# Hybrid state-space and short-convolution block with adaptive norms and MLP

A Trainium2 kernel in Tile, and a series of changes to it. Each change is traced through the code, then its result is given.

The kernel walks a list of matmul windows; window n loads weights ahead, evacuates the PSUM tile of window n - 1, splits the weights of window n + 2 into F32R high and low parts, and issues its products in four quarters. After each quarter `run` calls the functions that `at` stored under `4 * w + q`, and these carry parts of the convolution and of the norms, the chunked scan, the sample-state update and the state output DMAs. Activations live in 63 SBUF slots of tag "act", window sums, window 2's apart, in two PSUM slots of tag "mm", and short results in four PSUM slots of tag "aux". TensorE does products and transposes, ScalarE and VectorE evacuate and compute, GpSimd masks, and SyncE issues most DMAs. Tile derives the waits between engines from which tile each instruction reads and writes.

## The inputs

The reference program's inputs, by name, type and shape:

~~~text
x_prompt: float32 [1, 512, 1024]
x_sample: float32 [8, 1, 1024]
c_prompt: float32 [1, 1024]
c_sample: float32 [8, 1024]
state_shortconv: float32 [1, 8, 2, 1024]
state_ssm_conv: float32 [1, 8, 3, 3072]
state_ssm: float32 [1, 8, 32, 64, 128]
w_ada: float32 [1, 1024, 6144]
b_ada: float32 [1, 6144]
norm1_g: float32 [1, 1024]
w_in: float32 [1, 1024, 10272]
conv_a_w: float32 [1, 3, 1024]
w_a_out: float32 [1, 1024, 1024]
conv_b_w: float32 [1, 4, 3072]
conv_b_b: float32 [1, 3072]
dt_bias: float32 [1, 32]
a_log: float32 [1, 32]
d_skip: float32 [1, 32]
ssm_norm_g: float32 [1, 2048]
w_b_out: float32 [1, 2048, 1024]
w_o: float32 [1, 1024, 1024]
norm2_g: float32 [1, 1024]
w_mlp1: float32 [1, 1024, 4096]
w_mlp2: float32 [1, 4096, 1024]
norm_f_g: float32 [1024]
~~~

## The kernel

This version passes the check below.

~~~python
from contextlib import ExitStack
import concourse.bass as bass
import concourse.tile as tile
from concourse import mybir
from concourse._compat import with_exitstack
from concourse.masks import make_identity, make_upper_triangular
F32 = mybir.dt.float32
F32R = mybir.dt.float32r
BF16 = mybir.dt.bfloat16
AF = mybir.ActivationFunctionType
ALU = mybir.AluOpType
AX = mybir.AxisListType
PSUM = bass.MemoryType.PSUM
DRAM = bass.MemoryType.DRAM
P = 128
D = 1024
KT = D // P
NP = 512
NS = 8
T = NP + NS
TH = T // 2
NC = NP // P
NPAIR = 16
NXB = 24
NFF = 32
SLOT = 532
NSLOT = 63
EPS = 1e-6
C_B, C_C, C_H, C_Z, C_X = 0, 1024, 2048, 3072, 5120
C_DT, C_GA, C_GB = 8192, 8224, 9248
@with_exitstack
def tile_hybrid_step(
    ctx: ExitStack,
    tc: tile.TileContext,
    x_prompt, x_sample, c_prompt, c_sample, state_shortconv, state_ssm_conv, state_ssm,
    w_ada, b_ada, norm1_g, w_in, conv_a_w, w_a_out, conv_b_w, conv_b_b, dt_bias, a_log,
    d_skip, ssm_norm_g, w_b_out, w_o, norm2_g, w_mlp1, w_mlp2, norm_f_g,
    y_prompt, y_sample, nsc_prompt, nbc_prompt, nss_prompt, nsc_sample, nbc_sample, nss_sample,
):
    nc = tc.nc
    x_prompt, x_sample = x_prompt[0], x_sample.rearrange("b l d -> (b l) d")
    w_ada, w_in, w_a_out, w_b_out = w_ada[0], w_in[0], w_a_out[0], w_b_out[0]
    w_o, w_mlp1, w_mlp2 = w_o[0], w_mlp1[0], w_mlp2[0]
    V, S, G, PE, SY = nc.vector, nc.scalar, nc.gpsimd, nc.tensor, nc.sync
    cp = ctx.enter_context(tc.tile_pool(name="cp", bufs=1))
    wp = ctx.enter_context(tc.tile_pool(name="wp", bufs=3))
    ap = ctx.enter_context(tc.tile_pool(name="ap", bufs=NSLOT))
    sp = ctx.enter_context(tc.tile_pool(name="sp", bufs=4))
    pp = ctx.enter_context(tc.tile_pool(name="pp", bufs=2, space=PSUM))
    dp = ctx.enter_context(tc.tile_pool(name="dp", bufs=1, space=DRAM))
    ctx.enter_context(tc.manual_schedule(engines={
        mybir.EngineType.PE, mybir.EngineType.Activation, mybir.EngineType.DVE, mybir.EngineType.SP,
        mybir.EngineType.Pool}))
    uid = [0]
    def nm(s):
        uid[0] += 1
        return f"{s}_{uid[0]}"
    def const(shape, name, dtype=F32):
        return cp.tile(shape, dtype, name=name, tag=name)
    def act(name, dtype=F32):
        return ap.tile([P, SLOT], dtype, name=nm(name), tag="act", bufs=NSLOT)
    def pre(name):
        return ap.tile([P, SLOT], F32, name=nm(name), tag="pre", bufs=3)
    def small(shape, name):
        return sp.tile(shape, F32, name=nm(name), tag="small", bufs=4)
    def aux(name):
        return pp.tile([P, 512], F32, name=nm(name), tag="aux", bufs=4)
    def mmtile(name):
        return pp.tile([P, 2, 512], F32, name=nm(name), tag="mm", bufs=2)
    def halves(ap_):
        return ap_.rearrange("p (h c) -> p h c", h=2)
    def chunks(ap_):
        return ap_.rearrange("p (c q) -> p c q", c=NC)
    def tt(out, in0, in1, op):
        V.tensor_tensor(out=out, in0=in0, in1=in1, op=op)
    def stt(out, in0, scalar, in1, op0=ALU.mult, op1=ALU.add):
        V.scalar_tensor_tensor(out=out, in0=in0, scalar=scalar, in1=in1, op0=op0, op1=op1)
    def ts_(out, in0, s1, s2=None, op0=ALU.mult, op1=ALU.add):
        if s2 is None:
            V.tensor_scalar(out=out, in0=in0, scalar1=s1, scalar2=None, op0=op0)
        else:
            V.tensor_scalar(out=out, in0=in0, scalar1=s1, scalar2=s2, op0=op0, op1=op1)
    def a_copy(out, in_, func=AF.Copy, **kw):
        S.activation(out=out, in_=in_, func=func, **kw)
    def mm(out, lhsT, rhs, start=True, stop=True):
        PE.matmul(out, lhsT=lhsT, rhs=rhs, start=start, stop=stop)
    xa = {}
    def load_xa(c, h):
        xa[c, h] = t = act("xa")
        src = x_prompt[c * P:(c + 1) * P] if c < NC else x_sample
        SY.dma_start(out=t[0:P if c < NC else NS, 0:512], in_=src[:, h * 512:(h + 1) * 512])
    for c in range(2):
        load_xa(c, 0)
    cl = wp.tile([P, KT, 256], F32, name="cl", tag="w", bufs=3).rearrange("p k n -> p (k n)")
    SY.dma_start(out=cl[0:1, 0:D], in_=c_prompt)
    SY.dma_start(out=cl[1:9, 0:D], in_=c_sample)
    for c, h in ((2, 0), (3, 0), (4, 0), (4, 1), (0, 1), (1, 1), (2, 1), (3, 1)):
        load_xa(c, h)
    ident = const([P, P], "ident")
    make_identity(nc, ident)
    cT = const([P, KT, 32], "cT")
    ssq = const([P, 5, 2], "ssq")
    G.memset(cT, 0.0)
    G.memset(ssq, 1.0)
    pw0, pw1, pw2 = act("pw"), act("pw"), act("pw")
    p1, p2, sta, stb = pw0[:, 0:P], pw0[:, P:2 * P], pw2[:, 0:P], pw2[:, P:2 * P]
    r0 = 0
    P1 = {}
    for keys, src, n in ((("b_ada",), b_ada[0].rearrange("(n p) -> n p", p=P), 48),
                         (("n1",), norm1_g[0].rearrange("(n p) -> n p", p=P), 8),
                         (("cbb",), conv_b_b[0].rearrange("(n p) -> n p", p=P), 24),
                         (("ca0", "ca1", "ca2"), conv_a_w[0].rearrange("k (n p) -> (k n) p", p=P), 8),
                         (("n2",), norm2_g[0].rearrange("(n p) -> n p", p=P), 8),
                         (("ng",), ssm_norm_g[0].rearrange("(n p) -> n p", p=P), 16)):
        G.dma_start(out=p1[r0:r0 + n * len(keys), :], in_=src)
        for key in keys:
            P1[key] = r0
            r0 += n
    G.dma_start(out=p2[0:96, :], in_=conv_b_w[0].rearrange("k (n p) -> (k n) p", p=P))
    ones = const([P, P], "ones")
    G.memset(ones, 1.0)
    tri = const([P, P], "tri")
    make_upper_triangular(nc, tri, val=1.0, diag=True)
    wdt = act("wdt")[:, 0:256].rearrange("p (k n) -> p k n", n=32)
    G.dma_start(out=wdt, in_=w_in[:, C_DT:C_DT + 32].rearrange("(k p) n -> p k n", p=P))
    bc_rows = state_ssm_conv[0].rearrange("b k (t p) -> (b k t) p", p=P)
    G.dma_start(out=pw1[:, 0:384].rearrange("r (g p) -> r g p", p=P),
                in_=bc_rows[0:384].rearrange("(g r) p -> r g p", r=P))
    G.dma_start(out=pw1[0:120, 384:512], in_=bc_rows[384:504])
    G.dma_start(out=stb[0:72, :], in_=bc_rows[504:576])
    G.dma_start(out=sta, in_=state_shortconv[0].rearrange("b k (t p) -> (b k t) p", p=P))
    bias_h = const([P, 32], "bias_h")
    G.dma_start(out=bias_h, in_=dt_bias.partition_broadcast(P).rearrange("q o h -> q (o h)"))
    alog_h = const([P, 32], "alog_h")
    G.dma_start(out=alog_h, in_=a_log.partition_broadcast(P).rearrange("q o h -> q (o h)"))
    dsk_h = const([P, 32], "dsk_h")
    G.dma_start(out=dsk_h, in_=d_skip.partition_broadcast(P).rearrange("q o h -> q (o h)"))
    dtt = const([P, 5, 32], "dtt")
    G.memset(dtt, 0.0)
    ssf = const([P, 5, KT], "ssf")
    G.memset(ssf, 1.0)
    wd = [act("wd", F32R)[:, 0:512].rearrange("p (k n) -> p k n", n=P) for _ in range(2)]
    for i in range(2):
        G.memset(wd[i].bitcast(F32), 0.0)
    mod = {}
    def load_ada(prms, blk):
        out = []
        for prm in prms:
            c0 = D * prm + 256 * blk
            for i in range(2):
                half = []
                for kh in range(2):
                    t = act("wa")
                    v = t[:, 0:512].rearrange("p (k n) -> p k n", n=P)
                    SY.dma_start(out=v, in_=w_ada[512 * kh:512 * kh + 512, c0 + i * P:c0 + (i + 1) * P]
                                 .rearrange("(k p) n -> p k n", p=P))
                    half.append(v)
                out.append(half)
        return out
    def ada_block(wt, prms, blk, gkey=None):
        ps = aux("pada")
        for k in range(KT):
            for j in range(4):
                mm(ps[32 * j:32 * j + 32, 0:P], cT[:, k, :], wt[j][k // 4][:, k % 4, :], k == 0, k == KT - 1)
        ms = sp.tile([P, P], F32, name=nm("ms"), tag="ms", bufs=2)
        a_copy(ms, ps[:, 0:P])
        def rest():
            ps2 = aux("padt")
            PE.transpose(ps2[:, 0:P], ms, ident)
            view = ps2[:, 0:P].rearrange("p (j r) -> p j r", j=4)
            for i, prm in enumerate(prms):
                m = const([P, 2, 9], f"mod_{prm}_{blk}")
                tt(m, view[:, 2 * i:2 * i + 2, 0:9],
                   par("b_ada", 8 * prm + 2 * blk, 2).unsqueeze(2).to_broadcast([P, 2, 9]), ALU.add)
                if gkey and prm in (1, 4):
                    stt(m, m, 1.0, par(gkey, 2 * blk, 2).unsqueeze(2).to_broadcast([P, 2, 9]), ALU.add, ALU.mult)
                mod[prm, blk] = m
        return rest
    def mp(prm, k):
        return mod[prm, k // 2][:, k % 2, 0:1]
    def msm(prm, k):
        return mod[prm, k // 2][:, k % 2, 1:9]
    wins, tiles, splits = [], {}, {}
    hooks, mid, end = {}, 1, 3
    mats = {"in": w_in, "a": w_a_out, "b": w_b_out, "o": w_o, "m1": w_mlp1, "m2": w_mlp2}
    def win(mat, r0, c0, i, xs, evac=None, first=True, last=True, n1=TH):
        wins.append(((mat, r0, c0), i, xs, evac, first, last, n1))
    def load_w(key):
        if key not in tiles:
            mat, r0, c0 = key
            t = wp.tile([P, KT, 256], F32, name=nm("wt"), tag="w", bufs=3)
            SY.dma_start(out=t, in_=mats[mat][r0:r0 + D, c0:c0 + 256].rearrange("(k p) n -> p k n", p=P))
            tiles[key] = t
    def split_w(n):
        key, i = wins[n][0:2]
        src = tiles[key][:, :, i * P:(i + 1) * P]
        hi = wp.tile([P, KT, P], F32R, name=nm("wh"), tag="wh", bufs=3)
        lo = wp.tile([P, KT, P], F32R, name=nm("wl"), tag="wl", bufs=3)
        a_copy(hi, src)
        (G if n < 3 else V).tensor_tensor(out=lo, in0=src, in1=hi.bitcast(F32), op=ALU.subtract)
        splits[n] = (hi, lo)
    def half(ps, h):
        return ps[h] if isinstance(ps, list) else ps[:, h, :]
    def product(ps, n, ks):
        hi, lo = splits[n]
        xs, first, last, n1 = wins[n][2](), *wins[n][4:7]
        for k in ks:
            xh, xl = xs[k]
            for i, (w_, x_) in enumerate(((hi, xh), (hi, xl), (lo, xh))):
                for h in range(2):
                    nh = n1 if h else TH
                    mm(half(ps, h)[:, 0:nh], w_[:, k, :], x_[:, h * TH:h * TH + nh],
                       first and k == 0 and i == 0, last and k == KT - 1 and i == 2)
    def split(v, n=T):
        hi = act("hi", F32R)
        lo = act("lo", F32R)
        a_copy(hi[:, 0:n], v[:, 0:n])
        tt(lo[:, 0:n], v[:, 0:n], hi.bitcast(F32)[:, 0:n], ALU.subtract)
        return hi, lo
    def at(q, w, fn, *args):
        hooks.setdefault(4 * w + q, []).append((fn, args))
    def run(w, q):
        while 4 * w + q in hooks:
            for fn, args in hooks.pop(4 * w + q):
                fn(*args)
    rst = const([P, 11, NXB], "rst")
    xs_all = const([P, NS, NPAIR], "xs_all")
    bexp = const([P, NS, NPAIR], "bexp")
    cexp = const([P, NS, NPAIR], "cexp")
    szs = const([P, NPAIR, NS], "szs")
    mst = const([P, 10, KT], "mst")
    xbc, szt = {}, {}
    ct, btok, cbm = {}, {}, {}
    ys = [None] * NPAIR
    def xbc_evac(ps, w, t):
        raw, cv = act("raw"), act("cv")
        views = ([(halves(raw[:, 0:T]), halves(cv[:, 0:T]), ps[:, :, 0:TH])] if not isinstance(ps, list) else
                 [(raw[:, h * TH:(h + 1) * TH], cv[:, h * TH:(h + 1) * TH], ps[h][:, 0:TH]) for h in range(2)])
        for r_, c_, p_ in views:
            a_copy(r_, p_)
            a_copy(c_, p_, AF.Identity, scale=par2[:, 72 + t:73 + t], bias=par("cbb", t))
        for k in (2, 1, 0):
            stt(cv[:, 3 - k:NP], raw[:, 0:NP - 3 + k], par2[:, 24 * k + t:24 * k + t + 1], cv[:, 3 - k:NP])
        V.tensor_copy(out=rst[:, :, t], in_=raw[:, NP - 3:T])
        xbc[t] = cv
        def finish():
            stt(cv[:, NP:T], raw[:, NP:T], par2[:, 72 + t:73 + t], pb[:, t, :])
            a_copy(cv[:, 0:T], cv[:, 0:T], AF.Silu)
            if t < 16:
                V.tensor_copy(out=xs_all[:, :, t], in_=cv[:, NP:T])
            else:
                g, dst = t % 4, bexp if t < 20 else cexp
                V.tensor_copy(out=dst[:, :, 4 * g:4 * g + 4], in_=cv[:, NP:T].unsqueeze(2).to_broadcast([P, NS, 4]))
        at(end, w + 1, finish)
        if t < 16:
            for d, f in ((3, scan1), (4, scan2), (5, scan3)):
                at(mid, w + d, f, t)
        elif t >= 20:
            at(mid, w + 2, bc_group, t - 20)
    def bc_group(g):
        bt, ct_ = xbc.pop(16 + g), xbc.pop(20 + g)
        pt, pcb = aux("pbt"), aux("pcb")
        for c in range(NC):
            cs = slice(c * P, (c + 1) * P)
            PE.transpose(pt[:, cs], bt[:, cs], ident)
            mm(pcb[:, cs], bt[:, cs], ct_[:, cs])
        btok[g], cbm[g], ct[g] = act("btok"), act("cbm"), ct_
        a_copy(btok[g][:, 0:NP], pt)
        a_copy(cbm[g][:, 0:NP], pcb)
    scan = {}
    def scan_w(j):
        st = scan[j] = {}
        pab = [aux("pab") for _ in range(2)]
        for h in range(2):
            mm(pab[h], selb[:, 2 * j + h:2 * j + h + 1].to_broadcast([96, P]), at3)
        e2 = st["e2"] = act("e2")
        segs = st["seg"] = [act("seg") for _ in range(2)]
        for h in range(2):
            hd, rows, sv = 2 * j + h, slice(64 * h, 64 * h + 64), chunks(segs[h][:, 0:NP])
            tt(sv, chunks(pab[h]), acs[:, :, hd:hd + 1].to_broadcast([P, NC, P]), ALU.subtract)
            G.affine_select(out=sv, in_=sv, pattern=[[0, NC], [1, P]], compare_op=ALU.is_ge, fill=-1e30,
                            base=0, channel_multiplier=-1)
            a_copy(e2[rows, 0:384], pab[h][rows, P:NP], AF.Exp)
        for h in range(2):
            a_copy(segs[h][:, 0:NP], segs[h][:, 0:NP], AF.Exp)
        at(mid, cur[0] + 1, scan_m, j)
    def scan_m(j):
        for seg in scan[j]["seg"]:
            tt(seg[:, 0:NP], seg[:, 0:NP], cbm[j // 4][:, 0:NP], ALU.mult)
    def scan1(j):
        hv, xT_, st = slice(2 * j, 2 * j + 2), xbc[j], scan[j]
        ptx = aux("ptx")
        for c in range(NC):
            PE.transpose(ptx[:, c * P:(c + 1) * P], xT_[:, c * P:(c + 1) * P], ident)
        pv = ptx.rearrange("p (c h e) -> p c h e", c=NC, h=2)
        for key, f in (("xdec", dd), ("xdt", dtt)):
            st[key] = act(key)
            tt(st[key][:, 0:NP].rearrange("p (c h e) -> p c h e", c=NC, h=2), pv,
               f[:, 0:NC, hv].unsqueeze(3).to_broadcast([P, NC, 2, 64]), ALU.mult)
    def scan2(j):
        g, st = j // 4, scan[j]
        pst = aux("pst")
        for c in range(NC):
            cs = slice(c * P, (c + 1) * P)
            mm(pst[:, cs], btok[g][:, cs], st["xdec"][:, cs])
        hc = st["hc"] = act("hc")
        a_copy(hc[:, 0:P], pst[:, 0:P])
        for c in range(1, NC):
            for h in range(2):
                a = c * P + h * 64
                stt(hc[:, a:a + 64], hc[:, a - P:a - P + 64], cd[:, c, 2 * j + h:2 * j + h + 1], pst[:, a:a + 64])
    def scan3(j):
        g, st, xT_, sz = j // 4, scan.pop(j), xbc.pop(j), szt.pop(j)
        hc, e2 = st["hc"], st["e2"]
        pyd, pyo = aux("pyd"), aux("pyo")
        for c in range(NC):
            cs = slice(c * P, (c + 1) * P)
            for h in range(2):
                mm(pyd[64 * h:64 * h + 64, cs], st["xdt"][:, c * P + 64 * h:c * P + 64 * h + 64], st["seg"][h][:, cs])
        for c in range(1, NC):
            cs = slice(c * P, (c + 1) * P)
            mm(pyo[:, cs], hc[:, (c - 1) * P:c * P], ct[g][:, cs])
        PE.transpose(pyo[:, 0:P], hc[:, 3 * P:4 * P], ident)
        y = act("y")
        stt(y[:, 0:NP], xT_[:, 0:NP], dcol[:, j:j + 1], pyd)
        tt(e2[:, 0:384], pyo[:, P:NP], e2[:, 0:384], ALU.mult)
        hf = sp.tile([P, P], F32, name=nm("hf"), tag="hf", bufs=2)
        a_copy(hf, pyo[:, 0:P])
        tt(y[:, P:NP], y[:, P:NP], e2[:, 0:384], ALU.add)
        tt(y[:, 0:NP], y[:, 0:NP], sz[:, 0:NP], ALU.mult)
        ys[j] = y
        at(end, cur[0] + 1, lambda: SY.dma_start(
            out=nss_prompt[0, 0, 2 * j:2 * j + 2].rearrange("h p n -> (h p) n"), in_=hf))
    def z_evac(ps, w, j):
        t = act("sz")
        a_copy(halves(t[:, 0:T]), ps[:, :, 0:TH], AF.Silu)
        V.tensor_copy(out=szs[:, j, :], in_=t[:, NP:T])
        szt[j] = t
    cg, acv, ya, yah = {}, {}, {}, []
    def ac_evac(ps, w, k):
        cg[k] = act("cg")
        a_copy(halves(cg[k][:, 0:T]), ps[:, :, 0:TH])
    def ah_evac(ps, w, k):
        m, cv = act("m"), act("acv")
        tt(halves(m[:, 0:T]), ps[:, :, 0:TH], halves(cg.pop(k)[:, 0:T]), ALU.mult)
        acv[k] = cv
        def finish():
            a_copy(cv[:, 0:NP], m[:, 0:NP], AF.Copy, scale=par("ca2", k))
            for kk in (1, 0):
                stt(cv[:, 2 - kk:NP], m[:, 0:NP - 2 + kk], par(f"ca{kk}", k), cv[:, 2 - kk:NP])
            stt(cv[:, NP:T], m[:, NP:T], par("ca2", k), pa[:, k, :])
            V.tensor_copy(out=mst[:, :, k], in_=m[:, NP - 2:T])
        at(end, w + 1, finish)
    def ab_evac(ps, w, k):
        t = ya[k] = acv.pop(k)
        tt(halves(t[:, 0:T]), ps[:, :, 0:TH], halves(t[:, 0:T]), ALU.mult)
    smp = {}
    st_in = state_ssm[0].rearrange("b (j h) p n -> (b j) (h p n)", h=2)
    st_out = nss_sample[0].rearrange("b (j h) p n -> (b j) (h p n)", h=2)
    def sample_prep():
        swk = act("swk")
        smp["x"], smp["b"], smp["c"], smp["y"] = (swk[:, i * P:(i + 1) * P] for i in range(4))
        smp["dec"] = const([P, 2], "sdec")
        a_copy(smp["dec"], sdt[:, 1, :], AF.Exp)
        pq = aux("pq")
        for i, t in enumerate((xs_all, bexp, cexp)):
            PE.transpose(pq[:, i * P:(i + 1) * P], t.rearrange("p b j -> p (b j)"), ident)
        for h in range(2):
            ts_(smp["x"][:, h * 64:(h + 1) * 64], pq[:, h * 64:(h + 1) * 64], sdt[:, 0, h:h + 1])
        V.tensor_copy(out=smp["b"], in_=pq[:, P:2 * P])
        V.tensor_copy(out=smp["c"], in_=pq[:, 2 * P:3 * P])
    def sample_load(q):
        smp[q] = pre("hn")
        SY.dma_start(out=smp[q][:, 0:512], in_=st_in[:, q * 512:(q + 1) * 512])
    def sample_slice(q):
        hn, t1 = smp.pop(q), act("t1")
        v3 = lambda t: t[:, 0:512].rearrange("p (e n) -> p e n", n=P)
        tt(v3(t1), smp["x"][:, 4 * q:4 * q + 4].unsqueeze(2).to_broadcast([P, 4, P]),
           smp["b"].unsqueeze(1).to_broadcast([P, 4, P]), ALU.mult)
        stt(hn[:, 0:512], hn[:, 0:512], smp["dec"][:, q // 16:q // 16 + 1], t1[:, 0:512])
        tt(v3(t1), v3(hn), smp["c"].unsqueeze(1).to_broadcast([P, 4, P]), ALU.mult)
        V.tensor_reduce(out=smp["y"][:, 4 * q:4 * q + 4], in_=v3(t1), op=ALU.add, axis=AX.X)
        at(end, cur[0] + 1, lambda: SY.dma_start(out=st_out[:, q * 512:(q + 1) * 512], in_=hn[:, 0:512]))
    def sample_out():
        pys = aux("pys")
        PE.transpose(pys[:, 0:P], smp["y"], ident)
        yss, yq = (act("yss")[:, 0:P].rearrange("p (b j) -> p b j", j=NPAIR) for _ in range(2))
        tt(yss, xs_all, dcol.unsqueeze(1).to_broadcast([P, NS, NPAIR]), ALU.mult)
        tt(yss, yss, pys[:, 0:P].rearrange("p (b j) -> p b j", j=NPAIR), ALU.add)
        tt(yss, yss, szs.rearrange("p j b -> p b j"), ALU.mult)
        tt(yq, yss, yss, ALU.mult)
        ysq = small([P, 4, NS], "ysq")
        V.tensor_reduce(out=ysq, in_=yq.rearrange("p b (g j) -> p g b j", g=4), op=ALU.add, axis=AX.X)
        for g in range(4):
            V.tensor_copy(out=grp[g][:, NP:T], in_=ysq[:, g, :])
        for j in range(NPAIR):
            V.tensor_copy(out=ys[j][:, NP:T], in_=yss[:, :, j])
    def conv_states(t0):
        stg = act("stg")
        V.tensor_copy(out=stg[:, 0:88].rearrange("p (r t) -> p r t", t=8), in_=rst[:, :, t0:t0 + 8])
        pr = aux("pr")
        PE.transpose(pr[0:88, 0:P], stg[:, 0:88], ident)
        rt = act("rt")
        a_copy(rt[0:88, 0:P], pr[0:88, 0:P])
        def out():
            for r in range(11):
                dst = nbc_prompt[0, 0, r] if r < 3 else nbc_sample[0, r - 3, 2]
                SY.dma_start(out=dst[t0 * P:(t0 + 8) * P].rearrange("(t p) -> t p", p=P),
                             in_=rt[r * 8:r * 8 + 8, 0:P])
        at(end, cur[0] + 1, out)
    def conv_states_a():
        pr = aux("pr")
        PE.transpose(pr[0:80, 0:P], mst.rearrange("p r t -> p (r t)"), ident)
        rt = act("rt")
        a_copy(rt[0:80, 0:P], pr[0:80, 0:P])
        def out():
            for r in range(10):
                dst = nsc_prompt[0, 0, r] if r < 2 else nsc_sample[0, r - 2, 1]
                SY.dma_start(out=dst.rearrange("(t p) -> t p", p=P), in_=rt[r * 8:r * 8 + 8, 0:P])
            SY.dma_start(out=nbc_sample[0, :, 0:2, :], in_=state_ssm_conv[0, :, 1:3, :])
            SY.dma_start(out=nsc_sample[0, :, 0:1, :], in_=state_shortconv[0, :, 1:2, :])
        at(end, cur[0] + 1, out)
    def rstd_small(v, n, inv, r):
        q = small([P, n], "q")
        ts_(v, v, inv, EPS)
        a_copy(r, v, AF.Sqrt)
        V.reciprocal(out=r, in_=r)
        tt(q, r, r, ALU.mult)
        tt(q, q, v, ALU.mult)
        ts_(q, q, -0.5, 1.5)
        tt(r, r, q, ALU.mult)
    def rstd_rows(sqs, inv, r):
        n, pq, v = len(sqs), aux("pq"), small([P, 5 * len(sqs)], "v")
        V.memset(v, 1.0)
        for i, sq in enumerate(sqs):
            for c in range(5):
                m = P if c < NC else NS
                mm(pq[0:m, c * n + i:c * n + i + 1], sq[:, c * P:c * P + m], ones[:, 0:1])
        V.tensor_copy(out=v[:, 0:NC * n], in_=pq[:, 0:NC * n])
        V.tensor_copy(out=v[0:NS, NC * n:5 * n], in_=pq[0:NS, NC * n:5 * n])
        rstd_small(v, 5 * n, inv, r)
    def spread(r, n, i, out):
        prb, prs = aux("prb"), aux("prs")
        for c in range(NC):
            mm(prb[:, c * P:(c + 1) * P], r[:, c * n + i:c * n + i + 1].to_broadcast([P, P]), ident)
        mm(prs[:, 0:NS], r[0:NS, NC * n + i:NC * n + i + 1].to_broadcast([NS, P]), ident[0:NS, 0:NS])
        a_copy(out[:, 0:NP], prb)
        V.tensor_copy(out=out[:, NP:T], in_=prs[:, 0:NS])
    def add_square(acc, t, first, n=T):
        d = acc if first else act("sqt")
        a_copy(d[:, 0:n], t[:, 0:n], AF.Square)
        if not first:
            tt(acc[:, 0:n], acc[:, 0:n], d[:, 0:n], ALU.add)
    grp = {}
    yn = [None] * NPAIR
    def norm_a(g, i):
        if i == 0:
            grp[g] = act("sq")
        for j in (4 * g + 2 * i, 4 * g + 2 * i + 1):
            add_square(grp[g], ys[j], j == 4 * g, NP)
    rn = const([P, 20], "rn")
    def norm_r():
        rstd_rows([grp[g] for g in range(4)], 1.0 / 512, rn)
    def norm_b(g):
        grp[g] = act("rb")
        spread(rn, 4, g, grp[g])
    def norm_c(g, i):
        for j in (4 * g + 2 * i, 4 * g + 2 * i + 1):
            y = ys[j]
            stt(y[:, 0:T], y[:, 0:T], par("ng", j), grp[g][:, 0:T], ALU.mult, ALU.mult)
            yn[j] = split(y)
    ma, gate, mg = {}, {}, []
    gscr = dp.tile([16, P, T], F32, name="gscr", tag="gscr")
    def g_evac(ps, w, k):
        sg = act("sg")
        a_copy(halves(sg[:, 0:T]), ps[:, :, 0:TH], AF.Sigmoid)
        at(end, w + 1, lambda: SY.dma_start(out=gscr[k], in_=sg[:, 0:T]))
    def load_gate(k):
        gate[k] = pre("sgr")
        SY.dma_start(out=gate[k][:, 0:T], in_=gscr[k])
    def ao_evac(ps, w, k):
        ma[k] = act("ma")
        tt(halves(ma[k][:, 0:T]), ps[:, :, 0:TH], halves(gate.pop(k)[:, 0:T]), ALU.mult)
    def bo_evac(ps, w, k):
        s = act("s")
        tt(halves(s[:, 0:T]), ps[:, :, 0:TH], halves(gate.pop(8 + k)[:, 0:T]), ALU.mult)
        tt(s[:, 0:T], s[:, 0:T], ma.pop(k)[:, 0:T], ALU.add)
        mg.append(split(s))
    x2, u2 = [], []
    sq2 = {}
    def residual(x_, xo, ps, prm, o):
        t = small([P, NS], "rs")
        tt(t, ps[:, 1, NP - TH:TH], msm(prm, o), ALU.mult)
        tt(t, t, xo[:, NP:T], ALU.add)
        stt(halves(x_[:, 0:T]), ps[:, :, 0:TH], mp(prm, o), halves(xo[:, 0:T]))
        V.tensor_copy(out=x_[:, NP:T], in_=t)
    xrs = {}
    def load_x(k):
        xrs[k] = pre("xr")
        SY.dma_start(out=xrs[k][:, 0:T], in_=xscr[k])
    def wo_evac(ps, w, k):
        x_ = act("x2")
        residual(x_, xrs.pop(k), ps, 2, k)
        x2.append(x_)
        v = act("v2")
        ts_(v[:, 0:NP], x_[:, 0:NP], mp(4, k))
        tt(v[:, NP:T], x_[:, NP:T], msm(4, k), ALU.mult)
        V.tensor_copy(out=v[:, T:T + 9], in_=mod[3, k // 2][:, k % 2, :])
        V.memset(v[:, T + 9:SLOT], 0.0)
        u2.append(split(v, SLOT))
        if k == 0:
            sq2[0] = act("sq")
        add_square(sq2[0], x_, k == 0)
    rx = const([P, 5], "rx")
    def norm2_r():
        rstd_rows([sq2[0]], 1.0 / D, rx)
    def norm2_b():
        sq2[1] = act("rb")
        spread(rx, 1, 0, sq2[1])
    hm = []
    def m1_evac(ps, w):
        sh, r = small([P, 9], "sh"), act("relu")
        tt(halves(r[:, 0:T]), ps[:, :, 0:TH], halves(sq2[1][:, 0:T]), ALU.mult)
        V.tensor_copy(out=sh, in_=ps[:, 1, TH:TH + 9])
        tt(r[:, NP:T], r[:, NP:T], sh[:, 1:9], ALU.add)
        a_copy(r[:, 0:NP], r[:, 0:NP], AF.Relu, bias=sh[:, 0:1])
        a_copy(r[:, NP:T], r[:, NP:T], AF.Relu)
        tt(r[:, 0:T], r[:, 0:T], r[:, 0:T], ALU.mult)
        hm.append(split(r))
    gbc = []
    def load_g():
        for h in range(2):
            gbc.append(pre("gbc"))
            SY.dma_start(out=gbc[h][:, 0:512], in_=norm_f_g[h * 512:(h + 1) * 512].partition_broadcast(P))
    yo = [[None, None] for _ in range(5)]
    def m2_evac(ps, w, o, half):
        residual(x2[o], x2[o], ps, 5, o)
        if half:
            if o < KT - 1:
                at(mid, w + 1, finish_tile, o)
            else:
                finish_tile(o)
    def finish_tile(o):
        h, i = o // 4, o % 4
        if i == 0:
            for c in range(5):
                yo[c][h] = act("yo")
        pt, pts = aux("pt"), aux("pts")
        for c in range(NC):
            PE.transpose(pt[:, c * P:(c + 1) * P], x2[o][:, c * P:(c + 1) * P], ident)
        PE.transpose(pts[0:NS, 0:P], x2[o][:, NP:T], ident)
        junk_ = act("junk")
        for c in range(5):
            n = P if c < NC else NS
            src = pt[:, c * P:(c + 1) * P] if c < NC else pts[0:NS, 0:P]
            a_copy(junk_[0:n, 0:P], src, AF.Square, accum_out=ssf[0:n, c, o:o + 1])
            tt(yo[c][h][0:n, i * P:(i + 1) * P], src, gbc[h][0:n, i * P:(i + 1) * P], ALU.mult)
    u = []
    U = lambda: u
    def in_pair(c0, evac, *keys):
        for i in range(2):
            win("in", 0, c0, i, U, lambda ps, w, i=i: evac(ps, w, keys[i]))
    def bc_pairs(g):
        in_pair(C_X + 2048 + g * P, xbc_evac, 16 + g, 17 + g)
        in_pair(C_X + 2560 + g * P, xbc_evac, 20 + g, 21 + g)
    for i in range(8):
        if i % 4 == 0:
            bc_pairs(i // 2)
        for e, table in enumerate((mid, end)):
            at(table, len(wins) + 3, scan_w, 2 * i + e)
        in_pair(C_X + 256 * i, xbc_evac, 2 * i, 2 * i + 1)
        in_pair(C_Z + 256 * i, z_evac, 2 * i, 2 * i + 1)
    W_A = len(wins)
    for q in range(4):
        for c0, evac in ((C_C, ac_evac), (C_H, ah_evac), (C_B, ab_evac)):
            in_pair(c0 + 256 * q, evac, 2 * q, 2 * q + 1)
    W_GA = len(wins)
    for q in range(4):
        in_pair(C_GA + 256 * q, g_evac, 2 * q, 2 * q + 1)
    W_GB = len(wins)
    for q in range(4):
        in_pair(C_GB + 256 * q, g_evac, 8 + 2 * q, 9 + 2 * q)
    W_AO = len(wins)
    for k in range(KT):
        win("a", 0, 256 * (k // 2), k % 2, lambda: yah, lambda ps, w, k=k: ao_evac(ps, w, k))
    W_BO = len(wins)
    for k in range(KT):
        for a in range(2):
            win("b", D * a, 256 * (k // 2), k % 2, lambda a=a: yn[8 * a:8 * a + 8],
                (lambda ps, w, k=k: bo_evac(ps, w, k)) if a else None, a == 0, a == 1)
    W_WO = len(wins)
    for k in range(KT):
        win("o", 0, 256 * (k // 2), k % 2, lambda: mg, lambda ps, w, k=k: wo_evac(ps, w, k))
    W_M = len(wins)
    for hf_ in range(2):
        for q in range(16):
            win("m1", 0, 2048 * hf_ + 256 * (q // 2), q % 2, lambda: u2, m1_evac, n1=SLOT - TH)
        for k in range(KT):
            for a in range(2):
                win("m2", 2048 * hf_ + D * a, 256 * (k // 2), k % 2, lambda a=a, h=hf_: hm[16 * h + 8 * a:16 * h + 8 * a + 8],
                    (lambda ps, w, k=k, h=hf_: m2_evac(ps, w, k, h)) if a else None, a == 0, a == 1)
    NW = len(wins)
    def split_ya(k):
        yah.append(split(ya.pop(k)))
    ada_w = {}
    def ada_load(prms, k):
        ada_w[prms, k] = []
        for prm in prms:
            for i in range(2):
                t = act("wa")
                SY.dma_start(out=t[:, 0:512], in_=w_ada[k * P:(k + 1) * P, D * prm + 512 * i:D * prm + 512 * i + 512])
                ada_w[prms, k].append(t)
    def ada_step(prms, k):
        if k == 0:
            ada_w[prms] = aux("pada")
        ps = ada_w[prms]
        for j, t in enumerate(ada_w.pop((prms, k))):
            mm(ps[32 * j:32 * j + 32, :], cT[:, k, :], t[:, 0:512], k == 0, k == KT - 1)
        if k == KT - 1:
            ms = act("ms")
            a_copy(ms[:, 0:512], ps)
            at(mid, cur[0] + 1, ada_finish, prms, ms)
    def ada_finish(prms, ms):
        ps = aux("padt")
        for s4 in range(4):
            PE.transpose(ps[:, s4 * P:(s4 + 1) * P], ms[:, s4 * P:(s4 + 1) * P], ident)
        view = ps.rearrange("p (s j r) -> p j s r", s=4, j=4)
        for i, prm in enumerate(prms):
            m = const([P, KT, 9], f"mod_{prm}")
            tt(m.rearrange("p (j s) r -> p j s r", s=4), view[:, 2 * i:2 * i + 2, :, 0:9],
               par("b_ada", 8 * prm, 8).rearrange("p (j s) -> p j s", s=4).unsqueeze(3).to_broadcast([P, 2, 4, 9]),
               ALU.add)
            if prm == 4:
                stt(m, m, 1.0, par("n2", 0, 8).unsqueeze(2).to_broadcast([P, KT, 9]), ALU.add, ALU.mult)
            for b in range(4):
                mod[prm, b] = m[:, 2 * b:2 * b + 2, :]
    for d, prms in ((2, (2, 4)), (12, (3, 5))):
        for k in range(KT):
            at(end, W_A + d + k - 2, ada_load, prms, k)
            at(mid, W_A + d + k, ada_step, prms, k)
    at(mid, W_A + 1, sample_prep)
    for q in range(32):
        w = W_A + 2 + q
        at(end, w - 1, sample_load, q)
        at(end, w, sample_slice, q)
    W_S = W_A + 2 + 32
    at(mid, W_S, sample_out)
    for i in range(3):
        at(mid, W_GA + 2 * i + 2, conv_states, 8 * i)
    at(mid, W_AO, conv_states_a)
    for k in range(KT):
        at(end, W_GB + k - 1, split_ya, k)
        at(end, W_AO + k - 2, load_gate, k)
        at(end, W_BO + 2 * k - 1, load_gate, 8 + k)
    for g, w in enumerate((W_GB + 4, W_GB + 7, W_AO + 2, W_AO + 4)):
        for i in range(2):
            at(end, W_GA + 2 * g + i, norm_a, g, i)
            at(end, w + i, norm_c, g, i)
        at(mid, w, norm_b, g)
    at(mid, W_GB + 3, norm_r)
    for k in range(KT):
        at(end, W_WO - 2 + k, load_x, k)
    at(mid, W_M, norm2_r)
    at(end, W_M, norm2_b)
    at(end, W_M + 4, load_g)
    cur = [0]
    firsts = {}
    for n, wn in enumerate(wins):
        firsts.setdefault(wn[0], n)
    load_order = sorted(firsts, key=lambda k: firsts[k])
    state = {"load": 0, "split": 0}
    def loads_to(n):
        while state["load"] < len(load_order) and firsts[load_order[state["load"]]] <= n:
            load_w(load_order[state["load"]])
            state["load"] += 1
    def splits_to(n):
        while state["split"] < NW and state["split"] <= n:
            split_w(state["split"])
            state["split"] += 1
    A1 = (0, 1)
    loads_to(0)
    ada_w[A1, 0] = load_ada(A1, 0)
    ada_w[A1, 1] = load_ada(A1, 1)
    loads_to(2)
    for b in (2, 3):
        ada_w[A1, b] = load_ada(A1, b)
    loads_to(4)
    dmy = const([P, 1], "dmy")
    junk = pre("junk")
    def x_square(c, h):
        n = P if c < NC else NS
        a_copy(junk[0:n, 0:512], xa[c, h][0:n, 0:512], AF.Square, accum_out=ssq[0:n, c, h:h + 1])
    a_copy(dmy, ident[:, 0:1], AF.Silu)
    for c in range(2):
        x_square(c, 0)
    a_copy(cl[0:9, 0:D], cl[0:9, 0:D], AF.Silu)
    a_copy(dmy, ident[:, 0:1], AF.Sqrt)
    for c, h in ((2, 0), (3, 0), (4, 0), (4, 1), (0, 1), (1, 1), (2, 1), (3, 1)):
        x_square(c, h)
    xT = []
    def x_tile(k):
        px = aux("px")
        for c in range(NC):
            PE.transpose(px[:, c * P:(c + 1) * P], xa[c, k // 4][:, (k % 4) * P:(k % 4 + 1) * P], ident)
        xT.append(act("xT"))
        V.tensor_copy(out=xT[k][:, 0:NP], in_=px)
    par1 = const([P, P], "par1")
    par2 = const([P, 96], "par2")
    xss = const([P, KT, NS], "xss")
    for k in range(4):
        x_tile(k)
    pc = aux("pc")
    for k in range(KT):
        PE.transpose(pc[:, k * 32:k * 32 + 9], cl[0:9, k * P:(k + 1) * P], ident[0:9, 0:9])
    V.tensor_copy(out=cT[:, :, 0:9], in_=pc[:, 0:256].rearrange("p (k r) -> p k r", r=32)[:, :, 0:9])
    pxs = aux("pxs")
    for k in range(KT):
        PE.transpose(pxs[:, k * NS:(k + 1) * NS], xa[4, k // 4][0:NS, (k % 4) * P:(k % 4 + 1) * P],
                     ident[0:NS, 0:NS])
    V.tensor_copy(out=xss, in_=pxs[:, 0:KT * NS].rearrange("p (k n) -> p k n", n=NS))
    for k in range(4, 6):
        x_tile(k)
    def par(key, i, n=1):
        return par1[:, P1[key] + i:P1[key] + i + n]
    ssum = const([P, 5], "ssum")
    tt(ssum, ssq[:, :, 0], ssq[:, :, 1], ALU.add)
    rst1 = const([P, 5], "rst1")
    rstd_small(ssum, 5, 1.0 / D, rst1)
    for k in range(6, KT):
        x_tile(k)
    prb, prs = aux("prb"), aux("prs")
    for c in range(NC):
        mm(prb[:, c * P:(c + 1) * P], rst1[:, c:c + 1].to_broadcast([P, P]), ident)
    mm(prs[:, 0:NS], rst1[0:NS, 4:5].to_broadcast([NS, P]), ident[0:NS, 0:NS])
    rb1 = act("rb1")
    xns = const([P, KT, NS], "xns")
    V.tensor_copy(out=rb1[:, 0:NP], in_=prb)
    tt(xns, xss, prs[:, 0:NS].unsqueeze(1).to_broadcast([P, KT, NS]), ALU.mult)
    for k in range(KT):
        V.tensor_copy(out=xT[k][:, NP:T], in_=xss[:, k, :])
    sel = const([96, 32], "sel")
    selb = const([96, 32], "selb", BF16)
    for q in range(3):
        V.tensor_copy(out=sel[32 * q:32 * q + 32, :], in_=ident[32 * q:32 * q + 32, 32 * q:32 * q + 32])
    V.tensor_copy(out=selb, in_=sel)
    ppar = aux("ppar")
    PE.transpose(ppar[:, 0:P], p1, ident)
    PE.transpose(ppar[:, P:P + 96], p2[0:96, :], ident[0:96, 0:96])
    V.tensor_copy(out=par1, in_=ppar[:, 0:P])
    V.tensor_copy(out=par2, in_=ppar[:, P:P + 96])
    def make_u(b):
        us = small([P, 2, NS], "us")
        tt(us, xns[:, 2 * b:2 * b + 2, :], mod[1, b][:, :, 1:9], ALU.mult)
        tt(us, us, mod[0, b][:, :, 1:9], ALU.add)
        vs = []
        for i in range(2):
            k = 2 * b + i
            v, hi = act("v"), act("hi", F32R)
            stt(v[:, 0:NP], xT[k][:, 0:NP], mp(1, k), rb1[:, 0:NP], ALU.mult, ALU.mult)
            a_copy(hi[:, 0:NP], v[:, 0:NP], AF.Identity, bias=mp(0, k))
            a_copy(hi[:, NP:T], us[:, i, :])
            vs.append((v, hi))
        for i in range(2):
            v, hi = vs[i]
            lo = act("lo", F32R)
            stt(lo[:, 0:NP], v[:, 0:NP], mp(0, 2 * b + i), hi.bitcast(F32)[:, 0:NP], ALU.add, ALU.subtract)
            tt(lo[:, NP:T], us[:, i, :], hi.bitcast(F32)[:, NP:T], ALU.subtract)
            u.append((hi, lo))
    pb = const([P, NXB, NS], "pb")
    pa = const([P, KT, NS], "pa")
    def cached_rows():
        ps, ps1 = aux("pcs"), aux("pcs")
        for g in range(4):
            n = P if g < 3 else 120
            PE.transpose(ps[:, g * P:g * P + n], pw1[0:n, g * P:(g + 1) * P], ident[0:n, 0:n])
        PE.transpose(ps1[:, 0:72], stb[0:72, :], ident[0:72, 0:72])
        PE.transpose(ps1[:, P:2 * P], sta, ident)
        v7 = ps[:, 0:504].rearrange("p (b k t) -> p b k t", k=3, t=NXB)
        v1 = ps1[:, 0:72].rearrange("p (b k t) -> p b k t", b=1, k=3)
        va = ps1[:, P:2 * P].rearrange("p (b k t) -> p b k t", k=2, t=KT)
        pbv, pav = pb.rearrange("p t b -> p b t"), pa.rearrange("p t b -> p b t")
        tmp = act("pbt")[:, 0:NXB * NS].rearrange("p (b t) -> p b t", t=NXB)
        for k in range(3):
            w_ = par2[:, 24 * k:24 * k + 24].unsqueeze(1)
            dst = tmp if k else pbv
            tt(dst[:, 0:7, :], v7[:, :, k, :], w_.to_broadcast([P, 7, NXB]), ALU.mult)
            tt(dst[:, 7:8, :], v1[:, :, k, :], w_, ALU.mult)
            if k:
                tt(pbv, pbv, tmp, ALU.add)
        tt(pbv, pbv, par("cbb", 0, 24).unsqueeze(1).to_broadcast([P, NS, NXB]), ALU.add)
        tmp = tmp[:, :, 0:KT]
        for k in range(2):
            tt(tmp if k else pav, va[:, :, k, :], par(f"ca{k}", 0, 8).unsqueeze(1).to_broadcast([P, NS, KT]), ALU.mult)
        tt(pav, pav, tmp, ALU.add)
    xscr = dp.tile([KT, P, T], F32, name="xscr", tag="xscr")
    start_ps = [mmtile("ps"), mmtile("ps"), [aux("ps") for _ in range(2)]]
    def start_product(n, b):
        product(start_ps[n], n, (2 * b, 2 * b + 1))
    def start_u(b, n):
        splits_to(n)
        ada_block(ada_w.pop((A1, b)), A1, b, "n1")()
        make_u(b)
    def keep_warm(n):
        pw = aux("pw")
        for _ in range(n):
            mm(pw[:, 0:P], ident, ident)
    start_u(0, 1)
    keep_warm(8)
    for n in range(2):
        start_product(n, 0)
    start_u(1, 2)
    start_product(2, 0)
    for n in range(2):
        start_product(n, 1)
    start_u(2, 2)
    start_product(2, 1)
    start_u(3, 2)
    for n in range(3):
        start_product(n, 2)
    cached_rows()
    for n in range(3):
        start_product(n, 3)
    for k in range(KT):
        SY.dma_start(out=xscr[k], in_=xT[k][:, 0:T])
    for i in range(2):
        src = wdt[:, 4 * i:4 * i + 4, :]
        a_copy(wd[i][:, :, 0:32], src)
        tt(wd[i][:, :, 32:64], src, wd[i].bitcast(F32)[:, :, 0:32], ALU.subtract)
    pdt = [aux("pdt") for _ in range(2)]
    for k in range(KT):
        for i in range(2):
            for h in range(2):
                mm(pdt[h][:, 0:TH], wd[k // 4][:, k % 4, :], u[k][i][:, h * TH:(h + 1) * TH],
                   k == 0 and i == 0, k == KT - 1 and i == 1)
    dcol = const([P, NPAIR], "dcol")
    V.tensor_copy(out=dcol[0:64, :], in_=dsk_h[0:64, 0:32:2])
    V.tensor_copy(out=dcol[64:P, :], in_=dsk_h[64:P, 1:32:2])
    NH = 160
    dtf = dtt.rearrange("p c h -> p (c h)")
    da = const([P, 5, 32], "da")
    acs = const([P, NC, 32], "acs")
    dd = const([P, NC, 32], "dd")
    cd = const([P, NC, 32], "cd")
    at3 = const([96, 512], "at3", BF16)
    sdt = const([P, 2, 2], "sdt")
    dsb = act("dsb")
    def dt_a():
        for h in range(2):
            a_copy(dsb[0:64, h * TH:(h + 1) * TH], pdt[h][0:64, 0:TH])
    def dt_b():
        pdd = aux("pdd")
        for c in range(5):
            n = P if c < NC else NS
            mm(pdd[0:n, c * 32:(c + 1) * 32], dsb[0:64, c * P:c * P + n], sel[0:64, :])
        tt(dtt[:, 0:NC, :], pdd[:, 0:P].rearrange("p (c h) -> p c h", h=32),
           bias_h.unsqueeze(1).to_broadcast([P, NC, 32]), ALU.add)
        tt(dtt[0:NS, NC, :], pdd[0:NS, P:NH], bias_h[0:NS, :], ALU.add)
        sm = act("sm")
        e_, s_, q_ = (sm[:, i * NH:(i + 1) * NH] for i in range(3))
        na = const([P, 32], "na")
        smp["na"], smp["e"] = na, e_
        a_copy(e_, dtf, AF.Abs)
        a_copy(e_, e_, AF.Exp, scale=-1.0)
        a_copy(na, alog_h, AF.Exp)
        ts_(s_, e_, 1.0, 2.0)
        V.reciprocal(out=s_, in_=s_)
        ts_(na, na, -1.0)
        gt = G.tensor_tensor
        gt(out=s_, in0=s_, in1=e_, op=ALU.mult)
        gt(out=q_, in0=s_, in1=s_, op=ALU.mult)
        G.tensor_scalar(out=e_, in0=q_, scalar1=2.0 / 17, scalar2=2.0 / 15, op0=ALU.mult, op1=ALU.add)
        for d in (13, 11, 9, 7, 5, 3, 1):
            gt(out=e_, in0=e_, in1=q_, op=ALU.mult)
            G.tensor_scalar(out=e_, in0=e_, scalar1=2.0 / d, scalar2=None, op0=ALU.add)
        gt(out=e_, in0=e_, in1=s_, op=ALU.mult)
    def dt_b2():
        na, e_ = smp.pop("na"), smp.pop("e")
        stt(dtf, dtf, 0.0, e_, ALU.max, ALU.add)
        tt(da, dtt, na.unsqueeze(1).to_broadcast([P, 5, 32]), ALU.mult)
        da3 = act("da3")[:, 0:384].rearrange("p (c r h) -> p c r h", r=3, h=32)
        V.tensor_copy(out=da3, in_=da[:, 0:NC, :].unsqueeze(2).to_broadcast([P, NC, 3, 32]))
        smp["da3"] = da3
        dscr = dp.tile([2, NS, 32], F32, name="dscr", tag="dscr")
        SY.dma_start(out=dscr[0], in_=dtt[0:NS, NC, :])
        SY.dma_start(out=dscr[1], in_=da[0:NS, NC, :])
        for i in range(2):
            SY.dma_start(out=sdt[:, i, :], in_=dscr[i].rearrange("b (j h) -> (b j) h", h=2))
    def dt_c():
        pac, pat3 = aux("pac"), aux("pat3")
        da_ = da[:, 0:NC, :].rearrange("p c h -> p (c h)")
        mm(pac[:, 0:P], tri, da_)
        mm(pac[:, P:2 * P], ones, da_)
        da3 = smp.pop("da3")
        for c in range(NC):
            mm(pat3[0:96, c * P:(c + 1) * P], da3[:, c].rearrange("p r h -> p (r h)"), tri)
        acf, ddf = acs.rearrange("p c h -> p (c h)"), dd.rearrange("p c h -> p (c h)")
        a_copy(acf, pac[:, 0:P])
        tt(ddf, pac[:, P:2 * P], acf, ALU.subtract)
        a_copy(ddf, ddf, AF.Exp)
        tt(ddf, ddf, dtf[:, 0:P], ALU.mult)
        a_copy(cd.rearrange("p c h -> p (c h)"), pac[:, P:2 * P], AF.Exp)
        a0, a1 = (act("a3")[0:96, 0:512] for _ in range(2))
        b0, b1 = (ap.tile([96, 512], BF16, name=nm("b3"), tag="act", bufs=NSLOT) for _ in range(2))
        a_copy(b0, pat3[0:96, :])
        tt(a0, pat3[0:96, :], b0, ALU.subtract)
        a_copy(b1, a0)
        tt(a1, a0, b1, ALU.subtract)
        V.tensor_copy(out=at3[0:32, :], in_=b0[0:32, :])
        V.tensor_copy(out=at3[32:64, :], in_=b1[32:64, :])
        V.tensor_copy(out=at3[64:96, :], in_=a1[64:96, :])
    at(mid, 3, dt_b)
    at(end, 4, dt_b2)
    at(mid, 5, dt_c)
    ps_of = dict(enumerate(start_ps))
    for n in range(2):
        wins[n][3](ps_of.pop(n), n)
        splits_to(3 + n)
    dt_a()
    for n in range(3, NW):
        cur[0] = n
        loads_to(n + 6)
        if wins[n - 1][3]:
            wins[n - 1][3](ps_of.pop(n - 1), n - 1)
        splits_to(n + 2)
        ps_of[n] = mmtile("ps") if wins[n][4] else ps_of.pop(n - 1)
        for q in range(4):
            product(ps_of[n], n, (2 * q, 2 * q + 1))
            for w in ([2, 3] if n == 3 and q == mid else [1, 2, 3] if n == 3 and q == end else [n]):
                run(w, q)
    cur[0] = NW
    wins[NW - 1][3](ps_of.pop(NW - 1), NW - 1)
    for q in range(4):
        run(NW, q)
    V.tensor_reduce(out=ssum, in_=ssf, op=ALU.add, axis=AX.X)
    rf = const([P, 5], "rf")
    rstd_small(ssum, 5, 1.0 / D, rf)
    for c in range(5):
        n = P if c < NC else NS
        for h in range(2):
            t = yo[c][h][0:n, 0:512]
            if h == 0:
                ts_(t, t, rf[0:n, c:c + 1])
            else:
                a_copy(t, t, AF.Copy, scale=rf[0:n, c:c + 1])
            dst = y_prompt[0, c * P:(c + 1) * P] if c < NC else y_sample.rearrange("b l d -> (b l) d")
            (SY if h == 0 else S).dma_start(out=dst[:, h * 512:(h + 1) * 512], in_=t)
_INS = ['x_prompt', 'x_sample', 'c_prompt', 'c_sample', 'state_shortconv', 'state_ssm_conv', 'state_ssm',
        'w_ada', 'b_ada', 'norm1_g', 'w_in', 'conv_a_w', 'w_a_out', 'conv_b_w', 'conv_b_b', 'dt_bias', 'a_log',
        'd_skip', 'ssm_norm_g', 'w_b_out', 'w_o', 'norm2_g', 'w_mlp1', 'w_mlp2', 'norm_f_g']
_OUTS = [((1, 512, 1024), 'float32'), ((8, 1, 1024), 'float32'), ((1, 1, 2, 1024), 'float32'),
         ((1, 1, 3, 3072), 'float32'), ((1, 1, 32, 64, 128), 'float32'), ((1, 8, 2, 1024), 'float32'),
         ((1, 8, 3, 3072), 'float32'), ((1, 8, 32, 64, 128), 'float32')]
def kernel(**inputs):
    import numpy as _np
    import concourse.bacc as _bacc
    import concourse.tile as _tile
    from concourse import mybir as _mybir
    from concourse.bass_utils import run_bass_kernel_spmd as _run
    nc = _bacc.Bacc("TRN2", target_bir_lowering=False, num_devices=1)
    arrays, args = {}, []
    for name in _INS:
        a = _np.ascontiguousarray(inputs[name])
        arrays[f"in_{name}_dram"] = a
        args.append(nc.dram_tensor(f"in_{name}_dram", a.shape, _mybir.dt.from_np(a.dtype), kind="ExternalInput").ap())
    for i, (shape, dtype) in enumerate(_OUTS):
        dt = _mybir.dt.from_np(_np.dtype(dtype))
        args.append(nc.dram_tensor(f"out_{i}_dram", shape, dt, kind="ExternalOutput").ap())
    with _tile.TileContext(nc) as tc:
        tile_hybrid_step(tc, *args)
    r = _run(nc, [arrays], core_ids=[0])
    return tuple(r.results[0][f"out_{i}_dram"] for i in range(len(_OUTS)))
~~~

## The check

Each version is built for the chip and then run in the instruction-level simulator with its race detector on. The run must end, and the outputs must be finite and agree with the reference within bounds. A version can fail by a data race (a PSUM bank conflict among them), a semaphore race, a deadlock, NaN or inf, wrong values, a read of memory that it has not written, or a refusal by the build. The simulator fills memory that was never written with NaN and refuses most reads of bytes that still belong to an earlier tile. Tile gives a tile its slot at its first write; tiles of one tag take their slots in the order in which the code first writes them, while other ready work may be reordered; a deadlock over slots is found when the kernel is built.

## Change 1, to the kernel above

~~~diff
--- before.py
+++ after.py
@@ -26,6 +26,8 @@
 SLOT = 532
 NSLOT = 63
 EPS = 1e-6
+PLAN = {"silu": (7, 11), "decay": (13, 15), "mask": (17, 17), "tok": (13, 17), "state": (17, 21), "out": (21, 25),
+        "bc_silu": 7, "bc": 9}
 C_B, C_C, C_H, C_Z, C_X = 0, 1024, 2048, 3072, 5120
 C_DT, C_GA, C_GB = 8192, 8224, 9248
 @with_exitstack
@@ -512,9 +514,8 @@
             sq2[0] = act("sq")
         add_square(sq2[0], x_, k == 0)
     rx = const([P, 5], "rx")
-    def norm2_r():
+    def rstd2():
         rstd_rows([sq2[0]], 1.0 / D, rx)
-    def norm2_b():
         sq2[1] = act("rb")
         spread(rx, 1, 0, sq2[1])
     hm = []
@@ -660,8 +661,7 @@
     at(mid, W_GB + 3, norm_r)
     for k in range(KT):
         at(end, W_WO - 2 + k, load_x, k)
-    at(mid, W_M, norm2_r)
-    at(end, W_M, norm2_b)
+    at(mid, W_M, rstd2)
     at(end, W_M + 4, load_g)
     cur = [0]
     firsts = {}
~~~

The change adds a PLAN table of hook offsets and merges norm2_r and norm2_b into one function, rstd2, run whole at the mid hook of window W_M. Two things are to be checked: whether sq2[0] holds the squares of all eight x2 tiles before rstd2 reads it, and whether the aux and act slots that rstd2 takes are released by work ordered ahead of their first writes.

The eight `wo_evac` windows run from `W_WO` to `W_M - 1`. The evacuation of the last one is called at the head of window n = `W_M`, before any `product` or `run` of that window, while `rstd2` runs after quarter 1. `add_square` writes the first square straight into `sq2[0]` and VectorE adds the other seven, over columns 0 to 519. `rstd_rows` reads up to column 4 * 128 + 8 = 520, so it reads all eight squares and no unwritten byte.

`rstd2` takes three of the four aux slots: `pq`, `prb`, `prs`. The previous aux user is `norm_b` at `W_AO + 4`, whose `spread` reads its two tiles in the same call. `prb` needs `rx`, which `rstd_small` computes from copies of `pq`; nothing there waits on later code.

The act tile `rb` follows the last `wo_evac` tiles and precedes `relu` of `m1_evac` in window `W_M + 1`. Even if `mg` is still counted after its last reads in window `W_M - 1`, live then are 16 of `mg`, 8 of `x2`, 16 of `u2` and `sq2[0]`, so `rb` is at most the 42nd of 63. `PLAN` has no reader.

Verdict: it passes the check.

Result: the version passed the check.

## Change 2, on top of change 1

~~~diff
--- before.py
+++ after.py
@@ -26,8 +26,6 @@
 SLOT = 532
 NSLOT = 63
 EPS = 1e-6
-PLAN = {"silu": (7, 11), "decay": (13, 15), "mask": (17, 17), "tok": (13, 17), "state": (17, 21), "out": (21, 25),
-        "bc_silu": 7, "bc": 9}
 C_B, C_C, C_H, C_Z, C_X = 0, 1024, 2048, 3072, 5120
 C_DT, C_GA, C_GB = 8192, 8224, 9248
 @with_exitstack
@@ -285,7 +283,6 @@
             a_copy(e2[rows, 0:384], pab[h][rows, P:NP], AF.Exp)
         for h in range(2):
             a_copy(segs[h][:, 0:NP], segs[h][:, 0:NP], AF.Exp)
-        at(mid, cur[0] + 1, scan_m, j)
     def scan_m(j):
         for seg in scan[j]["seg"]:
             tt(seg[:, 0:NP], seg[:, 0:NP], cbm[j // 4][:, 0:NP], ALU.mult)
~~~

The change deletes the PLAN table and removes the at call at the end of scan_w that names scan_m. Two things are to be checked: whether each seg tile has been multiplied by cbm[j // 4] before scan3 feeds it to the pyd matmuls, and whether every remaining line builds without the name PLAN.

`scan_w` fills each `seg` tile in three steps: `pab[h]` minus `acs`, the causal `affine_select`, and the `AF.Exp` copy. That leaves only the decay between two positions. The factor from B and C sits in `cbm`, written by `bc_group`, and the single instruction that joins the two is the `tt` in `scan_m`. `scan_m` is called only through a hook, and the deleted `at` was the only line that named it. Its definition stays, but nothing calls it.

`scan3` therefore feeds `st["seg"][h]` to the `pyd` matmuls as bare decay, and `cbm` has no reader. Each within-chunk term is weighted as if its C·B product were one. `pyd` goes into `y`, then through the gate, norm and output layers into `y_prompt`. The final states come from `scan2`, and the sample rows from `sample_slice`; neither reads `seg`.

No remaining line reads `PLAN`, so the build goes through. Every `seg` byte that is read is written and finite and its slot is released after `scan3`, so the kernel ends with `y_prompt` wrong.

Verdict: it gives wrong values.

Result: the version gave wrong values.

~~~text
output 0 (1, 512, 1024): relative error 8.319e-02 (under 2e-2 is asked for); farthest at (0, 132, 246): -1.5571790933609009 for -0.10897310823202133
output 1 (8, 1, 1024): relative error 1.321e-06 (under 2e-2 is asked for); farthest at (2, 0, 399): -4.466771125793457 for -4.466779708862305
output 2 (1, 1, 2, 1024): relative error 7.735e-07 (under 2e-2 is asked for); farthest at (0, 0, 0, 965): -8.782661437988281 for -8.782654762268066
output 3 (1, 1, 3, 3072): relative error 5.430e-07 (under 2e-2 is asked for); farthest at (0, 0, 0, 1104): 2.649040937423706 for 2.6490437984466553
output 4 (1, 1, 32, 64, 128): relative error 7.319e-06 (under 2e-2 is asked for); farthest at (0, 0, 28, 40, 57): 0.9339794516563416 for 0.934012770652771
[cut]
~~~

## Change 3, to the kernel above

~~~diff
--- before.py
+++ after.py
@@ -26,6 +26,9 @@
 SLOT = 532
 NSLOT = 63
 EPS = 1e-6
+PLAN = {"silu": (7, 11), "decay": (13, 15), "mask": (17, 17), "tok": (13, 17), "state": (17, 21), "out": (21, 25),
+        "bc_silu": 7, "bc": 9, "split": 0, "evac": 0,
+        "order": {"scan3": 3, "scan2": 2, "scan1": 1, "scan_w": -2, "scan_m": -1}}
 C_B, C_C, C_H, C_Z, C_X = 0, 1024, 2048, 3072, 5120
 C_DT, C_GA, C_GB = 8192, 8224, 9248
 @with_exitstack
@@ -221,7 +224,7 @@
         hooks.setdefault(4 * w + q, []).append((fn, args))
     def run(w, q):
         while 4 * w + q in hooks:
-            for fn, args in hooks.pop(4 * w + q):
+            for fn, args in sorted(hooks.pop(4 * w + q), key=lambda h: PLAN["order"].get(h[0].__name__, 0)):
                 fn(*args)
     rst = const([P, 11, NXB], "rst")
     xs_all = const([P, NS, NPAIR], "xs_all")
@@ -251,12 +254,14 @@
             else:
                 g, dst = t % 4, bexp if t < 20 else cexp
                 V.tensor_copy(out=dst[:, :, 4 * g:4 * g + 4], in_=cv[:, NP:T].unsqueeze(2).to_broadcast([P, NS, 4]))
-        at(end, w + 1, finish)
         if t < 16:
-            for d, f in ((3, scan1), (4, scan2), (5, scan3)):
-                at(mid, w + d, f, t)
-        elif t >= 20:
-            at(mid, w + 2, bc_group, t - 20)
+            e = t % 2
+            for key, f, args in (("silu", finish, ()), ("tok", scan1, (t,)), ("state", scan2, (t,)), ("out", scan3, (t,))):
+                at(PLAN[key][e], w - e, f, *args)
+        else:
+            at(PLAN["bc_silu"], w, finish)
+            if t >= 20:
+                at(PLAN["bc"], w, bc_group, t - 20)
     def bc_group(g):
         bt, ct_ = xbc.pop(16 + g), xbc.pop(20 + g)
         pt, pcb = aux("pbt"), aux("pcb")
@@ -283,7 +288,6 @@
             a_copy(e2[rows, 0:384], pab[h][rows, P:NP], AF.Exp)
         for h in range(2):
             a_copy(segs[h][:, 0:NP], segs[h][:, 0:NP], AF.Exp)
-        at(mid, cur[0] + 1, scan_m, j)
     def scan_m(j):
         for seg in scan[j]["seg"]:
             tt(seg[:, 0:NP], seg[:, 0:NP], cbm[j // 4][:, 0:NP], ALU.mult)
@@ -566,8 +570,9 @@
     for i in range(8):
         if i % 4 == 0:
             bc_pairs(i // 2)
-        for e, table in enumerate((mid, end)):
-            at(table, len(wins) + 3, scan_w, 2 * i + e)
+        for e in range(2):
+            at(PLAN["decay"][e], len(wins), scan_w, 2 * i + e)
+            at(PLAN["mask"][e], len(wins), scan_m, 2 * i + e)
         in_pair(C_X + 256 * i, xbc_evac, 2 * i, 2 * i + 1)
         in_pair(C_Z + 256 * i, z_evac, 2 * i, 2 * i + 1)
     W_A = len(wins)
@@ -919,11 +924,14 @@
     for n in range(3, NW):
         cur[0] = n
         loads_to(n + 6)
-        if wins[n - 1][3]:
-            wins[n - 1][3](ps_of.pop(n - 1), n - 1)
-        splits_to(n + 2)
-        ps_of[n] = mmtile("ps") if wins[n][4] else ps_of.pop(n - 1)
+        early = n < 40
         for q in range(4):
+            if q == (PLAN["evac"] if early else 0) and wins[n - 1][3]:
+                wins[n - 1][3](ps_of.pop(n - 1), n - 1)
+            if q == (PLAN["split"] if early else 0):
+                splits_to(n + 2)
+            if q == 0:
+                ps_of[n] = mmtile("ps") if wins[n][4] else ps_of.pop(n - 1)
             product(ps_of[n], n, (2 * q, 2 * q + 1))
             for w in ([2, 3] if n == 3 and q == mid else [1, 2, 3] if n == 3 and q == end else [n]):
                 run(w, q)
~~~

The change takes hook positions from PLAN, registers scan_m beside scan_w, sorts each hook list by function name, and moves evacuation and splitting inside the quarter loop. Two things are to be checked: whether every sorted scan function runs after the hooks that fill its scan[j], cbm and btok entries, and whether the 63 act slots suffice with scan1 ahead of scan2 and scan2 ahead of scan3.

`at` stores under `4 * w + q`, and `w - e` is the pair's first X window B. For j even and odd, `scan_w` lands at 4B+13 and 4B+15, `scan_m` at 4B+17 for both, `scan1` at 4B+13 and 4B+17, `scan2` at 4B+17 and 4B+21, `scan3` at 4B+21 and 4B+25. The sort settles the ties: `scan_w` then `scan1`; both `scan_m`, `scan1(j+1)`, `scan2(j)`; `scan2(j+1)`, `scan3(j)`. Each reader follows its writer. `bc_group` runs at 17, 21, 97 and 101, and the first `scan_m` and `scan2` of those groups at 33, 65, 113 and 145.

The fullest of these hooks is key 165, window 41. Live act tiles are 16 of `u`, 14 of `ys`, `ct` and `btok`, two `cv`, two `sz`, five each for pairs 14 and 15, four `wa`, one `cg` and `swk`: 52. `scan2` adds `hc` and `scan3` adds `y`, 54 of 63. `scan_m` takes no aux tile, and each other scan function reads its one or two in its own call.

With "evac" and "split" at 0, evacuation, `splits_to` and `ps_of[n]` all precede the first product.

Verdict: it passes the check.

Result: the version passed the check.

## Change 4, on top of change 3

~~~diff
--- before.py
+++ after.py
@@ -224,7 +224,7 @@
         hooks.setdefault(4 * w + q, []).append((fn, args))
     def run(w, q):
         while 4 * w + q in hooks:
-            for fn, args in sorted(hooks.pop(4 * w + q), key=lambda h: PLAN["order"].get(h[0].__name__, 0)):
+            for fn, args in hooks.pop(4 * w + q):
                 fn(*args)
     rst = const([P, 11, NXB], "rst")
     xs_all = const([P, NS, NPAIR], "xs_all")
~~~

The change removes the sort from run, so the functions of one hook are called in the order in which at registered them. Two things are to be checked: whether scan_w fills scan[j] before scan1 and scan_m read it under registration order, and whether the act and aux slots first written in that order are freed by work that does not wait on later instructions.

All `scan_w` and `scan_m` hooks are registered while the window list is built; `scan1`, `scan2` and `scan3` are registered by `xbc_evac` inside the window loop. With B the pair's first X window, key 4B+13 runs `scan_w(j)` and then `scan1(j)`, and 4B+15 runs `scan_w(j+1)`. Key 4B+17 runs both `scan_m`, then `scan2(j)`, then `scan1(j+1)`. So `scan[j]` is filled before any reader. `scan3(j)` at 4B+21 and `scan3(j+1)` at 4B+25 follow the masks and their own `scan2`, at 4B+17 and 4B+21.

At 4B+17 the act order is now `hc`, `xdec`, `xdt`, and at 4B+21 it is `y`, `hc`. In the last pair's 4B+21, window 41, 52 act tiles are live. `y` makes 53 of 63, and `scan3` is the last reader of seven tiles before `hc` is written.

Aux tiles there come as `pq` of `sample_prep`, `pyd`, `pyo`, `pst`, four in four slots. Each is read inside the call that writes it, so a slot's next tile waits only on instructions earlier in the code.

Verdict: it passes the check.

Result: the version passed the check.
